# A change to a kernel

A Trainium2 kernel in raw Bass. Each change is traced through the code before it is run; then its result is given, and at the end why.

## The inputs

From the reference program:

~~~python
D_MODEL = 2048
BATCH = 1
SEQ = 256
DEPTH = 1
MEM_LEN = 256
MEM_HEADS = 4
MEM_HEAD_DIM = D_MODEL // MEM_HEADS
SC_W = D_MODEL // 4
SC_K = 3
RW_HEAD_DIM = 64
RW_W = D_MODEL // 4
RW_HEADS = RW_W // RW_HEAD_DIM
RW_LORA_W = 96
RW_LORA_A = 96
RW_LORA_G = 256
RW_DECAY_SCALE = math.exp(-0.5)
RW_LN_EPS = 64e-5
RET_HEADS = 4
RET_DK = 128
RET_DV = 2 * RET_DK
RET_CHUNK = 128
RET_LN_EPS = 1e-5
NSA_HEADS = 8
NSA_KV_HEADS = 2
NSA_DH = 64
NSA_GROUP = NSA_HEADS // NSA_KV_HEADS
CMP_LEN = 32
CMP_STRIDE = 16
CMP_HIDDEN = 256
SEL_BLOCK = 64
SEL_TOP = 16
WINDOW = 512
Q_BLOCK = 128
FFN_DIM = 5632
FFN_K = 3
ROPE_THETA = 10000.0
EPS = 1e-6
N_BRANCH = 4
SC_SIZES = (SC_W, SC_W, SC_W)
RW_SIZES = (RW_W, RW_W, RW_W, RW_LORA_W, RW_LORA_A, RW_LORA_G)
RET_SIZES = (RET_HEADS * RET_DK, RET_HEADS * RET_DK, RET_HEADS * RET_DV, RET_HEADS * RET_DV)
NSA_SIZES = (NSA_HEADS * NSA_DH,) + (NSA_KV_HEADS * NSA_DH,) * 6 + (NSA_HEADS * 3,)
GATE_SIZES = (D_MODEL,) * N_BRANCH
~~~

The reference program's inputs, by name, type and shape:

~~~text
x: float32 [1, 256, 2048]
mem: float32 [1, 256, 2048]
positions: int32 [1, 256]
ln_mix_pre: float32 [1, 2048]
ln_mix_post: float32 [1, 2048]
ln_mem_q: float32 [1, 2048]
ln_mem_kv: float32 [1, 2048]
ln_mem_post: float32 [1, 2048]
ln_ffn_pre: float32 [1, 2048]
ln_ffn_post: float32 [1, 2048]
w_in: float32 [1, 2048, 16088]
sc_conv: float32 [1, 3, 512]
rw_mu: float32 [1, 1984]
rw_w0: float32 [1, 512]
rw_w2: float32 [1, 96, 512]
rw_a0: float32 [1, 512]
rw_a2: float32 [1, 96, 512]
rw_g2: float32 [1, 256, 512]
rw_k_k: float32 [1, 512]
rw_k_a: float32 [1, 512]
rw_r_k: float32 [1, 8, 64]
rw_lnx_g: float32 [1, 512]
rw_lnx_b: float32 [1, 512]
nsa_cmp_pos: float32 [1, 2, 32, 64]
nsa_cmp_w1: float32 [1, 2, 2048, 256]
nsa_cmp_w2: float32 [1, 2, 256, 64]
w_branch: float32 [1, 2560, 2048]
w_out: float32 [1, 2048, 2048]
mem_wq: float32 [1, 2048, 2048]
mem_wkv: float32 [1, 2048, 4096]
mem_wo: float32 [1, 2048, 2048]
ffn_w_up: float32 [1, 2048, 11264]
ffn_conv_w: float32 [1, 3, 11264]
ffn_conv_b: float32 [1, 11264]
ffn_w_down: float32 [1, 5632, 2048]
~~~

## The kernel

This version passes the check below. Parts that the changes do not touch are left out, as marked.

~~~python
import math
from contextlib import ExitStack
import numpy as np
import concourse.bass as bass
from concourse import mybir
D = 2048
T = 256
P = 128
KT = D // P
MEM_HEADS, MEM_DH = 4, 512
RW_TILES, RW_CH = 4, 64
NCH = T // RW_CH
# ... lines 13 to 15 left out
NCMP = (T - 32) // 16 + 1
# ... lines 17 to 23 left out
def constant_columns():
    p = np.arange(P)
    i = np.arange(P)[None, :]
    cols = {}
# ... lines 28 to 32 left out
    rot = np.zeros((P, P))
# ... lines 34 to 36 left out
    cols["rot64"] = rot
    cols["ones64"] = (p[:, None] // 64 == i // 64).astype(float)
    cols["ones128"] = np.ones((P, P))
    for g in range(2):
        cols[f"dup{g}"] = (p[:, None] == 64 * g + i % 64).astype(float)
    s, t = (p % 64)[:, None], np.arange(64)[None, :]
    cols["strict"] = (s < t).astype(float)
    cols["incl"] = (s <= t).astype(float)
    for n in range(6):
        b = 1 << n
# ... lines 47 to 52 stand in the diff
    cols["cmp_neg"] = np.where(seen, 0.0, NEG)
    cols["cmp_seen"] = seen.astype(float)
    cols["inv_ret"] = (1.0 / 10000.0 ** np.linspace(0.0, 1.0, 64))[p % 64][:, None]
    cols["inv_nsa"] = (10000.0 ** (-np.arange(0, 64, 2) / 64.0))[p % 32][:, None]
    return cols
def decay_table():
    d = np.arange(T)[None, :] - np.arange(P)[:, None]
    out = []
    for h in range(RET_HEADS):
        lg = math.log(1.0 - 2.0 ** (-5.0 - h))
        dec = np.where(d >= 0, np.exp(np.maximum(d, 0) * lg), 0.0) * 128 ** -0.5
        out += [dec, dec[:, :P]]
    return np.concatenate(out, 1).astype(np.float32)
def build_constants():
    cols = constant_columns()
# ... lines 68 to 71 left out
    return np.concatenate([v for v in cols.values()], 1).astype(np.float32), at
# ... lines 73 to 76 left out
VEC_AT = {}
for _n, _c in VEC:
    VEC_AT[_n] = (sum(c for _, c in VEC[:len(VEC_AT)]), _c)
NVEC = sum(c for _, c in VEC)
GROUPS, GROUP_CHUNKS = 4, 21
MIX = ([("rw", i) for i in (4, 5, 6, 7, 0, 1, 2, 3, 8, 9, 10, 11)] + [("zw", 0), ("za", 0), ("rw", 12), ("rw", 13)]
       + [("sc", i) for i in range(12)] + [("kv", i) for i in range(6)] + [("cmp", i) for i in range(4)]
       + [("q", i) for i in range(4)]
       + [("rq", i) for i in range(4)] + [("rk", i) for i in range(4)] + [("rv", i) for i in range(8)]
       + [("rg", i) for i in range(8)])
M_GATES = len(MIX)
for _g in range(GROUPS):
    MIX += [("gate", 16 * _g + i) for i in range(16)] + [("br", 5 * _g + i) for i in range(5)]
NMIX = len(MIX)
# ... lines 91 to 97 stand in the diff
          (14, 16, P, ("rw", 13)))
SCALED = [("shift", 0), ("shift", 1), ("shift", 2), ("shift", 3), ("shift", 4), ("sc", 0), ("sc", 1), ("sc", 2), ("sc", 3),
          ("kv", 0), ("kv", 1), ("q", 0), ("rq", 0), ("rk", 0), ("rg", 0), ("rg", 1)]
SCALED = {key: n + 1 for n, key in enumerate(SCALED)}
def split_at(m, h):
    return 2 * m + h + 1 if m >= 2 else 2 * h + m + 1
M_WOUT = NMIX
# ... lines 105 to 119 left out
def program(nc, A, const_dram, decay_dram, const_at, out):
    f32, i32 = mybir.dt.float32, mybir.dt.int32
    ALU, ACT, AX = mybir.AluOpType, mybir.ActivationFunctionType, mybir.AxisListType
    MUL, ADD, SUB, MAX, MIN = ALU.mult, ALU.add, ALU.subtract, ALU.max, ALU.min
    ctx = ExitStack()
    with ctx:
        def sb(name, shape, dt=f32):
            return ctx.enter_context(nc.sbuf_tensor(name, shape, dt))
        sems = {}
        def sem(name):
            if name not in sems:
                sems[name] = ctx.enter_context(nc.semaphore(name))
            return sems[name]
# ... lines 133 to 145 left out
        def partr(a, *dims):
            return part(a, *dims, dt=mybir.dt.float32r)
        raw = part(0, 2, 2, 8, P)
        wsplit = [partr(8192, 2, 8, P), partr(10240, 2, 8, P), partr(4096, 2, 8, P), partr(6144, 2, 8, P)]
        H = partr(12288, KT, 2 * T)
        trig = part(20480, 2, 2, T)
        cross = part(21504, 2, T)
        gsig = part(22016, T)
        arena = part(22272, 27600)
        def cc(name):
            a, n = const_at[name]
            return cst[:, a:a + n]
        def vv(name, i=0, n=1, rows=P):
            a, _ = VEC_AT[name]
            return vec[0:rows, a + i:a + i + n]
        def slab(a, n, t=None):
            ap = arena[:, a:a + n]
            return ap if t is None else ap.rearrange("p (i t) -> p i t", t=t)
        bank = ctx.enter_context(nc.psum_tensor("bank", [P, 2, 512], f32))
        big = bank[:, :, 0:T]
        sm = ctx.enter_context(nc.psum_tensor("sm", [P, 6, 512], f32))
        A0 = 22272
# ... lines 168 to 173 left out
        sA = [slab(1024 * i, 1024) for i in range(4)]
        sB = [slab(8208 + 1024 * i, 1024) for i in range(4)]
        QR = slab(12304, 2048).rearrange("p (g two t) -> p g two t", two=2, t=64)
        sD = [slab(14352 + 1024 * i, 1024) for i in range(2)]
        sE = [slab(16400 + 1024 * i, 1024) for i in range(3)]
        scb = slab(19472, 1536).rearrange("p (b s t) -> p b s t", b=2, t=T)
        sct = slab(21008, 256)
        kvr = slab(21264, 1536, T)
        qn = slab(23056, 1024, T)
        kx = slab(24080, 2048).rearrange("p (b g h t) -> p b g h t", b=2, g=2, h=2)
        lora = slab(24080, 2048, 512)
        obr_sc = slab(26128, 1024, T)
        cw2k, cw2v = slab(27152, 256, P), slab(27408, 128, 64)
        vtok = slab(6160, 512).rearrange("p (b s c) -> p b s c", b=2, s=2)
        hidV = slab(6672, 256).rearrange("p (k g h c) -> p k g h c", k=2, g=2, h=2)
        vcx = slab(6928, 256, P)[0:64]
# ... lines 190 to 195 stand in the diff
        aa = slab(21264, 1024)
        gl, kk, tmp, bonus = sB
        Bd, Cd = sD
        Zr, Zk, Zv, Zl = [slab(4112 + 1024 * i, 1024) for i in range(4)]
# ... lines 200 to 207 left out
        hidK = small[:, 80:140].rearrange("p (k c) -> p k c", k=2)
# ... lines 209 to 220 left out
        rv = slab(12304, 2048).rearrange("p (s c) -> p s c", s=2)
# ... lines 222 to 254 left out
        def y_done(quad, n):
            return (sem("half_used"), 2 * (M_DOWN + 11 * quad + 10) + 2) if n else (sem("y_mm"), quad + 1)
        block = ctx.enter_context(nc.Block())
        @block.sync
        def _(sp):
            def load_x(q):
                sp.dma_start(xT[:, 4 * q:4 * q + 4, :], A["xT"][:, 4 * q:4 * q + 4, :]).then_inc(sem(f"x_loaded{q}"), 16)
            hl, split = [sem(f"half_loaded{i}") for i in range(4)], sem("lo_done")
            def load(m, w, at):
                cols = w.shape[1]
# ... lines 265 to 299 left out
            for j in range(KT):
                load(M_WOUT + j, A["w_out"][j], one)
                if j == 1:
                    sp.wait_ge(sem("half_used"), 2 * (M_WOUT - 3) + 2)
                    sp.dma_start(memn, A["memT"]).then_inc(sem("mem_loaded"), 16)
                if j == 3:
                    sp.wait_ge(sem("half_used"), 2 * (M_WOUT - 3) + 2)
# ... lines 307 to 322 left out
        def _(pe):
            outd, half_used, lo_done = sem("chunk_out"), sem("half_used"), sem("lo_done")
            def columns_of(pair, s):
                return bank[:, s, :] if pair == 0 else sm[:, 2 * pair - 2 + s, :]
            def token_half(n, h, s, x, k0, dst, first, last):
                w = wsplit[(2 * n + h) % 4].rearrange("p l k c -> p l (k c)").rearrange("p l (k c) -> p l k c", c=4 * P)
                pe.wait_ge(lo_done, 2 * n + h + 1)
                for j in range(2):
                    k = k0 + 2 * h + j
                    xh, xl = x[:, k, s * P:(s + 1) * P], x[:, k, T + s * P:T + (s + 1) * P]
                    pe.matmul(dst, xh, w[:, 0, j, :], start=first and h == 0 and j == 0, stop=False,
                              skip_group_check=True)
                    pe.matmul(dst, xh, w[:, 1, j, :], start=False, stop=False, skip_group_check=True)
                    mm = pe.matmul(dst, xl, w[:, 0, j, :], start=False, stop=last and h == 1 and j == 1,
                                   skip_group_check=True)
                return mm
            def retention_values(n, step):
# ... lines 340 to 345 left out
                for h, s in order:
                    if c == 0 and h == 0:
                        pe.wait_ge(outd, first - 1 + 4 * quad + s)
                    mm = token_half(n, h, s, H, 4 * c, bank[:, s, :], c == 0, c == 3)
                    if s == 1:
                        mm.then_inc(half_used, 1)
                    elif c == 3 and h == 1:
                        mm.then_inc(sem("rv_first"), 1)
            def gate_half(n, h):
                g, i = divmod(MIX[n][1], 16)
                unit, c = divmod(i, 4)
                for s in range(2):
                    if c == 0 and h == 0:
                        if g == 0 and unit == 0:
                            pe.wait_ge(outd, M_GATES - 1 + s)
# ... lines 361 to 369 left out
                mm.then_inc(half_used, 1)
            def branch_half(n, h):
                g, b = divmod(MIX[n][1], 5)
# ... lines 373 to 379 left out
                mm.then_inc(half_used, 1)
            def merged_turned(g):
                pe.wait_ge(sem("merged"), g + 1)
                for k in range(4):
                    for s in range(2):
                        c = k % 2 * T + s * P
# ... lines 386 to 391 stand in the diff
                    retention_values(n, h)
                    return
                if what == "gate":
                    gate_half(n, h)
                    return
# ... lines 397 to 406 stand in the diff
                for term in ("high", "low") if h == 0 else ("low", "high"):
# ... lines 408 to 422 stand in the diff
                w = wsplit[2 * n + q // 2]
                for k in range(4 * q, 4 * q + 4):
                    pe.matmul(bank[:, n, :], w[:, 0, k % 8, :], H[:, k, :], start=k == 0, stop=False, skip_group_check=True)
            def first_low(n, h):
                pe.wait_ge(lo_done, split_at(n, h))
                for k in range(8 * h, 8 * h + 8):
                    mm = pe.matmul(bank[:, n, T:2 * T], wsplit[2 * n + h][:, 1, k % 8, :], H[:, k, 0:T], start=False,
                                   stop=h == 1 and k == 15, skip_group_check=True)
                return mm
            at_half = [4]
            def go(n, h=0):
                while at_half[0] < 2 * n + h:
                    mix_half(*divmod(at_half[0], 2))
# ... lines 436 to 564 left out
            def nsa_dup():
                pe.wait_ge(sem("scaled"), SCALED["kv", 0])
# ... lines 567 to 570 left out
                mm.then_inc(sem("nsa_dup_mm"), 1)
            def nsa_rot_k():
                pe.wait_ge(sem("scaled"), SCALED["kv", 1])
# ... lines 574 to 591 left out
            def nsa_cmp_out():
                pe.wait_ge(sem("nsa_hid"), 1)
# ... lines 594 to 604 left out
            def nsa_rot_kc():
                pe.wait_ge(sem("nsa_ready"), 2)
                pe.matmul(sm[:, 4, 64:94], cc("rot64"), kc0, start=True, stop=True).then_inc(sem("nsa_rope_mm"), 1)
# ... lines 608 to 647 left out
            def unit_pv(u):
# ... lines 649 to 656 left out
                for h in range(2):
# ... lines 658 to 660 left out
                    mm = pe.matmul(sm[r, 4 + q % 2, P:T], vtok[:, b, 1, 64 * g:64 * g + 64],
                                   pT[:, 512 + h * P:512 + (h + 1) * P], start=False, stop=False,
                                   skip_group_check=True)
                if b == 1:
                    mm = pe.matmul(sm[:, 4 + q % 2, 0:T], vcx[:, g, :], pcT[:, q, :], start=False, stop=True,
                                   skip_group_check=True)
# ... lines 667 to 695 left out
            for q in range(4):
# ... lines 697 to 699 left out
                if q == 1:
                    first_low(0, 0).then_inc(half_used, 1)
            first_low(0, 1).then_inc(half_used, 1)
            first_low(1, 0).then_inc(half_used, 1)
            first_low(1, 1).then_inc(half_used, 1)
# ... lines 705 to 769 left out
            rw_chunk_b(2)
            go(37, 1)
            rw_chunk_c(2)
            go(38)
# ... lines 774 to 779 stand in the diff
            nsa_cmp_out()
            go(40)
            rw_mean()
            go(40, 1)
# ... lines 784 to 825 left out
            def low_products(m, h, at, x, k0, n, dst, stop):
                pe.wait_ge(lo_done, at(2, 2 * m + h + 1))
# ... lines 828 to 832 left out
            def products(m, at, x0, k0, n0, x1, k1, n1, dst, start=True, stop=True, split=None):
# ... lines 834 to 836 left out
                low_products(m, 0, at, x0, k0, n0, dst, False).then_inc(half_used, 1)
# ... lines 838 to 840 left out
                high_products(m, 1, at, x1, k1, n1, dst, False, stop).then_inc(half_used, 1)
# ... lines 842 to 847 left out
            def quarter(m, q, x):
                w, o, b = wsplit[(2 * m + q // 2) % 4], q % 2 * 4, bank[:, m % 2, :]
                pe.wait_ge(lo_done, 2 * m + q // 2 + 1)
# ... lines 851 to 856 left out
            def two_chunks(m, x, ready, base, between):
                pe.wait_ge(prod_out, m - R_OFF - 1)
                pe.wait_ge(ready, base + 2)
                half(m, 0, x, start=True).then_inc(half_used, 1)
# ... lines 861 to 868 left out
                quarter(m, 3, x).then_inc(half_used, 1)
                quarter(m + 1, 3, x).then_inc(half_used, 2)
# ... lines 871 to 874 left out
            def y_norm(value):
                pe.wait_ge(sem("y_acc"), value)
                pe.matmul(sm[:, 5, 0:T], cc("ones128"), acc, start=True, stop=True).then_inc(sem("norm_mm"), 1)
# ... lines 878 to 890 left out
            def values_half(quad, c, h, s):
# ... lines 892 to 895 left out
                pe.wait_ge(lo_done, 2 * m + h + 1)
# ... lines 897 to 903 left out
                if s != V_FIRST:
                    mm.then_inc(half_used, 1)
# ... lines 906 to 958 left out
            pe.matmul(sm[:, 5, 0:T], cc("ones128"), sq[:, 1, :], start=False, stop=True).then_inc(sem("norm_mm"), 1)
            for q in range(4):
                pe.wait_ge(sem("stream_split"), 12 + q + 1)
                for c in range(2):
# ... lines 963 to 965 left out
                    if q % 2 == 0:
                        pe.wait_ge(lo_done, 2 * m + q // 2 + 1)
                    w = wsplit[(2 * m + q // 2) % 4]
                    for k in range(4 * q, 4 * q + 4):
                        pe.matmul(bank[:, m % 2, :], w[:, 0, k % 8, :], X1[:, k, :], start=k == 0, stop=False,
                                  skip_group_check=True)
# ... lines 972 to 974 left out
                    if q == 1 and c == 0:
                        mm.then_inc(half_used, 1)
                    elif q == 3:
                        mm.then_inc(half_used, 1 + c)
# ... lines 979 to 986 left out
            def down_half(quad, c, h, s):
# ... lines 988 to 999 left out
                pe.wait_ge(lo_done, 2 * m + h + 1)
# ... lines 1001 to 1006 left out
                if s != FIRST:
                    mm.then_inc(half_used, 1)
# ... lines 1009 to 1023 left out
        def _(act):
            outd = sem("chunk_out")
            act.sem_inc(sem("prod_out"), 2)
            act.dma_start(vec[:, :], A["vec"]).then_inc(sem("gains_loaded"), 16)
            cp, idt = ACT.Copy, ACT.Identity
# ... lines 1029 to 1035 left out
            half_loaded, half_used = [sem(f"half_loaded{i}") for i in range(4)], sem("half_used")
            one = lambda k, v: v
            def high(m, h, at, n=8):
                act.wait_ge(half_loaded[2 * (m % 2) + h], at(8, 16 * (m // 2 + 1)))
                if m >= 2:
                    act.wait_ge(half_used, at(2, 2 * m + h - 3))
                act.activation(wsplit[(2 * m + h) % 4][:, 0, 0:n, :], raw[:, m % 2, h, 0:n, :], cp)                    .then_inc(sem("hi_done"), 1)
            def x_high(q):
                act.wait_ge(sem(f"x_loaded{q}"), 16)
                for k in range(4 * q, 4 * q + 4):
                    act.activation(H[:, k, 0:T], xT[:, k, :], cp, scale=vv("ln_mix_pre", k)).then_inc(sem("hsplit_high"), 1)
# ... lines 1047 to 1053 left out
            x_high(3)
            for q in range(4):
                act.activation(sq0[:, 4 * q:4 * q + 4, :], xT[:, 4 * q:4 * q + 4, :], ACT.Square) \
                   .then_inc(sem("x_sq"), 1)
# ... lines 1058 to 1064 stand in the diff
                    g, unit = i // 16, i // 4 % 4
                    if g == 0 and unit == 3:
                        act.wait_ge(sem("obr_split"), 1)
                    elif unit == 0:
                        act.wait_ge(sem("merged"), g)
                    for s in range(2):
                        z = bank[:, s, :] if unit == 0 else sm[:, 2 * unit - 2 + s, :]
# ... lines 1072 to 1082 stand in the diff
                    k, z = divmod(at_half[0], 2)
                    at_half[0] += 1
                    if z == 0:
                        if k:
                            high(k + 1, 1, one)
                    else:
                        high(k + 2, 0, one)
                        mix_cross(k)
            def trig_sin():
                act.wait_ge(sem("trig_arg"), 1)
# ... lines 1093 to 1125 left out
            def rw_gout():
                act.wait_ge(sem("rw_g_mm"), 1)
                act.activation(gl, sm[:, 0:2, :].rearrange("p b t -> p (b t)"), cp).then_inc(sem("rw_g_out"), 1)
            def wide(b, w=64):
                return sm[:, b:b + 2, :].rearrange("p b (g t) -> p (b g) t", t=w)
            def rw_v_out():
                act.wait_ge(sem("rw_s_mm"), 4)
                act.activation(g16(Vt), wide(2), cp).then_inc(sem("rw_v_out"), 1)
            def rw_c_out():
                act.wait_ge(sem("rw_s_mm"), 6)
                act.activation(g16(Ct), wide(2), cp).then_inc(sem("rw_s4_out"), 1)
# ... lines 1137 to 1139 left out
            def rw_rhs_out(c):
                act.wait_ge(sem("rw_rhs_mm"), c + 1)
                act.activation(q2(X0), quad(0, 0), cp).then_inc(sem("rw_rhs_out"), 1)
# ... lines 1143 to 1154 left out
            def nsa_kx():
                act.wait_ge(sem("zeroed"), 5)
                act.wait_ge(sem("nsa_dupk_mm"), 1)
                for h in range(2):
                    r = slice(64 * h, 64 * h + 64)
                    for b in range(2):
                        mm = act.activation(kx[r, b, :, h, :], sm[r, 4 + b, :].rearrange("p (g t) -> p g t", g=2), cp)
                mm.then_inc(sem("nsa_kx"), 1)
            def nsa_vt():
                act.wait_ge(sem("nsa_vtok_mm"), 1)
                act.activation(vtok.rearrange("p b s c -> p (b s c)"), sm[:, 4, :], cp).then_inc(sem("nsa_vtok"), 1)
            def nsa_vcx():
                act.wait_ge(sem("zeroed"), 7)
                act.wait_ge(sem("nsa_cmp_mm"), 2)
                for h in range(2):
                    r = slice(32 * h, 32 * h + 32)
                    mm = act.activation(vcx[r, :, 64 * h:64 * h + 64],
# ... lines 1172 to 1181 stand in the diff
                   .then_inc(sem("blk_high"), 1)
            def nsa_cmp_exp():
                act.wait_ge(sem("nsa_cmp_arg"), 1)
                act.activation(esc, esc, ACT.Exp, scale=NSA_SCALE).then_inc(sem("nsa_cmp_e"), 1)
            def nsa_pcT():
                act.wait_ge(sem("nsa_cmpT_mm"), 1)
                act.activation(pcT, sm[0:64, 4:6, :].rearrange("p b (q t) -> p (b q) t", t=T), cp) \
                   .then_inc(sem("nsa_pcT"), 1)
# ... lines 1190 to 1200 left out
            def unit_pT(u):
# ... lines 1202 to 1205 left out
                act.activation(pT[:, 512:768], sm[:, 3, 0:256], cp).then_inc(sem("nsa_pT"), 1)
                if u % 2 == 0 and u:
                    unit_o(u // 2 - 1)
            def unit_o(q):
                act.wait_ge(sem("nsa_pv_mm"), 2 * q + 2)
                act.activation(obr_nsa[:, q, :], sm[:, 4 + q % 2, 0:T], cp).then_inc(sem("nsa_o"), 1)
            def obr_high(src, n, x, name, need):
                act.wait_ge(sem(name), need)
                act.activation(X2[:, x:x + n, 0:T], src, cp).then_inc(sem("obr_high"), 1)
# ... lines 1215 to 1313 left out
            def cross_out(m, at, b):
                act.wait_ge(half_used, at(2, 2 * m + 2))
                act.activation(cross[:, b, :], bank[:, b, T:2 * T], cp).then_inc(sem("cross_out"), 1)
# ... lines 1317 to 1365 left out
            def turned(h):
                act.wait_ge(sem("ma_T_mm"), h + 1)
                act.activation(pmT[:, h % 2].rearrange("p s t -> p (s t)"), sm[:, 2, :], cp).then_inc(sem("ma_pT"), 1)
# ... lines 1369 to 1372 left out
            def values_out(quad, n):
# ... lines 1374 to 1376 left out
                else:
                    act.wait_ge(half_used, 2 * (M_MV + 4 * quad + 3) + 2)
# ... lines 1379 to 1402 left out
            def y_weighted(k):
                act.activation(yT[:, k, :], yT[:, k, :], cp, scale=vv("ln_mem_post", k)).then_inc(sem("y_weighted"), 1)
# ... lines 1405 to 1413 left out
            for q in range(4):
                act.wait_ge(sem("res_ready"), 4 + q + 1)
                for k in range(4 * q, 4 * q + 4):
                    act.activation(X1[:, k, 0:T], res[:, k, :], cp, scale=vv("ln_ffn_pre", k)).then_inc(sem("res_high"), 1)
                act.activation(msq[:, 4 * q:4 * q + 4, :], res[:, 4 * q:4 * q + 4, :], ACT.Square).then_inc(sem("res_sq"), 1)
            w2, b0 = VEC_AT["ffn_conv_w"][0] + 176, VEC_AT["ffn_conv_b"][0]
            def ffn_group(i, first, g, head):
                def inner_high(p):
                    act.wait_ge(sem("ffn_product"), i * PAIR_STEP + (2 * first + p + 1))
                    gt = slice(p, p + 1) if head else bass.ds(i * PAIR_STEP + p, 1)
                    act.activation(g[:, gt, 0:T], gtmp.unsqueeze(1), cp).then_inc(sem("g_high"), 1)
# ... lines 1425 to 1431 left out
                def gelu(p):
                    act.wait_ge(sem("ffn_tap"), at(2, 2 * (4 * first + 2 * p + 1)))
                    act.activation(ub[:, p % 2, 0, :], ub[:, p % 2, 0, :], ACT.Gelu_apprx_tanh).then_inc(sem("ffn_act"), 1)
# ... lines 1435 to 1474 left out
            def residual_scaled(n):
# ... lines 1476 to 1480 left out
                act.activation(x, x, cp, scale=root5c[:, s:s + 1]).then_inc(sem("res_T"), 1)
# ... lines 1482 to 1500 left out
        def _(pool):
# ... lines 1502 to 1508 left out
            pool.memset(kcx, 0.0).then_inc(sem("zeroed"), 1)
            pool.memset(zp[:, :, 0:1], 0.0).then_inc(sem("zeroed"), 1)
            pool.memset(seg, 1.0).then_inc(sem("zeroed"), 1)
            pool.wait_ge(sem("zeroed"), 3)
            pool.memset(g16(seg)[:, :, 0:1], 0.0).then_inc(sem("zeroed"), 1)
            def difference(m):
                a, b, rows, last = SHIFTS[m]
                pool.wait_ge(sem("scaled"), SCALED["shift", m])
                pool.tensor_tensor(Z[0:rows, a:b, :], zp[0:rows, a:b, 0:256], zp[0:rows, a:b, 1:257], SUB) \
# ... lines 1518 to 1526 left out
            pool.wait_ge(sem("rw_exps"), 2)
            pool.tensor_tensor(Bd, Bd, cs, MUL)
            pool.wait_ge(sem("rw_cum"), 4)
            pool.tensor_tensor(Cd, Zk, cs, MUL).then_inc(sem("rw_bc"), 1)
            pool.wait_ge(sem("rw_g_mm"), 1)
            pool.memset(kx, 0.0).then_inc(sem("zeroed"), 1)
            def short_conv(i):
                b, c, x, t = [scb[:, i % 2, s, :] for s in range(3)] + [sct]
                w = [vv("sc_conv", 4 * j + i) for j in range(3)]
                pool.wait_ge(sem("scaled"), SCALED["sc", i])
                link(pool.tensor_tensor(c, c, x, MUL))
                link(pool.tensor_scalar(x, c, w[2], None, MUL))
                link(pool.tensor_scalar(t, c, w[1], None, MUL))
                link(pool.tensor_tensor(x[:, 1:], x[:, 1:], t[:, :T - 1], ADD))
                link(pool.tensor_scalar(t, c, w[0], None, MUL))
                link(pool.tensor_tensor(x[:, 2:], x[:, 2:], t[:, :T - 2], ADD))
                pool.tensor_tensor(obr_sc[:, i, :], x, b, MUL).then_inc(sem("sc_done"), 1)
            for i in range(4):
                short_conv(i)
            pool.wait_ge(sem("sc_done"), 4)
            pool.sem_inc(sem("branches"), 1)
            pool.wait_ge(sem("rw_s_mm"), 4)
            pool.memset(slab(6672, 256), 0.0).then_inc(sem("zeroed"), 1)
            pool.memset(vcx, 0.0).then_inc(sem("zeroed"), 1)
            pool.wait_ge(sem("nsa_hid"), 1)
            pool.tensor_copy(hidV[:, :, :, 1, :].rearrange("p k g c -> p (k g) c"),
                             hidV[:, :, :, 0, :].rearrange("p k g c -> p (k g) c")).then_inc(sem("nsa_hidV"), 1)
# ... lines 1554 to 1608 left out
        def _(dve):
# ... lines 1610 to 1621 left out
            def scaled_quarter(dst, src, q, name, done, n):
                for k in range(4 * q, 4 * q + 4):
                    mm = stt(dst[:, k, :], src[:, k, :], vv(name, k), rstd[:, :], MUL, MUL)
                mark(mm, done, n)
            one = lambda k, v: v
            def low(m, h, at, n=8):
                dve.wait_ge(sem("hi_done"), at(2, split_at(m, h)))
                w = wsplit[(2 * m + h) % 4]
                tt(w[:, 1, 0:n, :], raw[:, m % 2, h, 0:n, :], w[:, 0, 0:n, :].bitcast(f32), SUB).then_inc(sem("lo_done"), 1)
            def token_shift(m):
                a, b, rows, _ = SHIFTS[m]
                dve.wait_ge(sem("rw_diff"), m + 1)
                for i in range(a, b):
                    mm = stt(Z[0:rows, i, :], Z[0:rows, i, :], vv("rw_mu", i, rows=rows), zp[0:rows, i, 1:257], MUL, ADD)
# ... lines 1636 to 1642 stand in the diff
                        dve.wait_ge(sem("rw_y_mm"), NCH)
                    for s in range(2):
                        if s == 0:
                            dve.wait_ge(sem("rv_first"), i // 4 + 1)
                        else:
                            dve.wait_ge(sem("half_used"), 2 * n + 2)
                        ts(rv[:, s, i // 4 * 512:i // 4 * 512 + 512], bank[:, s, :], rcol[:, s:s + 1], None, MUL) \
                            .then_inc(sem("chunk_out"), 1 if s else 3)
                    return
                if what == "br":
                    branch_product(n)
                    return
                dve.wait_ge(sem("mix_cross"), CROSSED[n])
                rows, s, c = P, bank[:, n % 2, 0:T], cross[:, n % 2, :]
                if what == "rw":
                    d = zp[:, i if i < 12 else i + 2, 1:257]
                elif what == "zw":
                    d, rows = zp[:, 12, 1:257], 96
                elif what == "za":
                    d, rows = zp[:, 13, 1:257], 120
                elif what == "sc":
                    if i >= 6 and i % 3 == 0:
                        dve.wait_ge(sem("sc_done"), i // 3 - 1)
# ... lines 1666 to 1680 stand in the diff
                    d = rqk[:, i, :]
                elif what == "rk":
                    d = rqk[:, 4 + i, :]
                else:
# ... lines 1685 to 1687 left out
                tt(d[0:rows], s[0:rows], c[0:rows], ADD).then_inc(sem("chunk_out"), 1)
            def branch_product(n):
                g, b = divmod(MIX[n][1], 5)
                unit = BRANCH_OF[b]
                dve.wait_ge(sem("half_used"), 2 * n + 2)
                dve.wait_ge(sem("gate_out"), 8 * g + 2 * unit + 2)
                z = bank[:, :, :] if unit == 0 else sm[:, 2 * unit - 2:2 * unit, :]
# ... lines 1695 to 1698 left out
            def merged_low(g):
                dve.wait_ge(sem("stream_high"), g + 1)
                tt(X1[:, 4 * g:4 * g + 4, T:2 * T], sm[:, 4:6, :].rearrange("p b (k t) -> p (b k) t", t=T),
                   X1[:, 4 * g:4 * g + 4, 0:T].bitcast(f32), SUB).then_inc(sem("stream_split"), 1)
# ... lines 1703 to 1721 left out
            def scaled(key, last, x, n):
                dve.wait_ge(sem("chunk_out"), AT[last] + 1)
                tt(x, x, bc(rstd[0:x.shape[0], :], n), MUL).then_inc(sem("scaled"), 1)
            def scaled_shift(m):
                a, b, _, last = SHIFTS[m]
                if m == 3:
                    dve.wait_ge(sem("chunk_out"), AT[last] + 1)
# ... lines 1729 to 1809 left out
            dve.wait_ge(sem("zeroed"), 4)
# ... lines 1811 to 1869 left out
            def level2(n):
                dve.wait_ge(sem("rw_p2_mm"), 2 * n - 1)
                mm = tt(g16(Xm), g16(Xm), wide(2), SUB)
                if n < 5:
                    dve.wait_ge(sem("rw_p2_mm"), 2 * n)
                    mm = tt(g16(Zm), g16(Zm), wide(0), SUB)
                mark(mm, "rw_x_ready", n + 1)
            def nsa_blocks(kv):
                dve.wait_ge(sem("nsa_dup_mm"), 1)
                src = sm[:, 4 + kv, :].rearrange("p (g c l o) -> p g c l o", g=2, l=8, o=2)
                for o in range(2):
                    r = slice(64 * o, 64 * o + 64)
                    for hi in range(2):
                        for g in range(2):
                            pos = vv("cmp_pos", 16 * kv + 8 * hi, 8)[r]
                            mm = tt(blk[r, kv, 8 * hi:8 * hi + 8, g, :],
                                    src[r, g, hi:hi + NCMP, :, o].rearrange("p c l -> p l c"),
                                    bl(pos, NCMP), ADD)
                mm.then_inc(sem("nsa_blk"), 1)
            def blk_low(kv):
                dve.wait_ge(sem("blk_high"), kv + 1)
                tt(blk2[:, 1, 480 * kv:480 * kv + 480], blk[:, kv].rearrange("p i g c -> p (i g c)"),
                   blk2[:, 0, 480 * kv:480 * kv + 480].bitcast(f32), SUB).then_inc(sem("blk_low"), 1)
            def u_out(c):
                dve.wait_ge(sem("rw_u_mm"), c + 1)
                dve.tensor_copy(q2(U), sm[:, 2:4, 0:128]).then_inc(sem("rw_u_out"), 1)
            q2 = lambda a: a.rearrange("p (b t) -> p b t", b=2)
            wc = WC.rearrange("p (i c) -> p i c", c=4)
            def state(c):
                dve.wait_ge(sem("rw_ds_mm"), c + 1)
# ... lines 1900 to 2050 left out
            def rw_output(step):
# ... lines 2052 to 2058 left out
                elif step == 2:
                    mark(tt(obr_rw, s4(Yc), s4(gl), MUL), "rw_yc", 3)
                    dve.sem_inc(sem("branches"), 1)
# ... lines 2062 to 2118 left out
            dve.sem_inc(sem("branches"), 2)
# ... lines 2120 to 2123 left out
            def ma_low(h):
                s = slice(4 * h, 4 * h + 4)
                dve.wait_ge(sem("ma_o_high"), h + 1)
                tt(X2[:, s, T:2 * T], sm[:, 3:5, :].rearrange("p b (k t) -> p (b k) t", t=T),
                   X2[:, s, 0:T].bitcast(f32), SUB).then_inc(sem("ma_o"), 1)
            def add_cross(dst, number, b):
                dve.wait_ge(sem("cross_out"), number)
                tt(dst, bank[:, b:b + 1, 0:T], cross[:, b:b + 1, :], ADD).then_inc(sem("prod_out"), 1)
            def crossed(m):
                return m - R_OFF - 1 - (KT if m >= M_WQ else 0)
            def low_quarter(dst, src, q, need, first, done):
                s = slice(4 * q, 4 * q + 4)
                dve.wait_ge(sem(need), first + q)
                tt(dst[:, s, T:2 * T], src[:, s, :], dst[:, s, 0:T].bitcast(f32), SUB).then_inc(sem(done), 1)
# ... lines 2138 to 2286 left out
            def residual_turned(n):
                b, t = divmod(n, 4)
                dst = resT[32 * t:32 * t + 32].rearrange("p s (k b c) -> p b s k c", b=4, c=32)[:, b]
                src = res[32 * b:32 * b + 32].rearrange("p k (s t c) -> p t s k c", s=2, c=32)[:, t]
                dve.transpose(dst, src).then_inc(sem("res_turned"), 1)
# ... lines 2292 to 2329 left out
def tiles(w, m=P):
    k = w.shape[0] // P
    return w.reshape(k, P, w.shape[1] // m, m).transpose(2, 1, 0, 3).reshape(w.shape[1] // m, P, k * m)
# ... lines 2333 to 2337 left out
def layout(x):
# ... lines 2339 to 2343 left out
    a["memT"] = x["mem"][0].T.reshape(KT, P, T).transpose(1, 0, 2)
    a["positions"] = x["positions"]
    a["w_rw"] = np.concatenate([tiles(w_in[:, RW:RW + 1536]), tiles(w_in[:, RW + 1728:RW + 1984])])
    za = np.concatenate([w_in[:, RW + 1632:RW + 1728], w_in[:, NSA + 1280:NSA + 1304], np.zeros((D, 8), np.float32)], 1)
    a["w_zwa"] = np.concatenate([tiles(w_in[:, RW + 1536:RW + 1664]), tiles(za)])
    sc = tiles(w_in[:, :1536])
    a["w_sc"] = sc.reshape(3, 4, P, -1).transpose(1, 0, 2, 3).reshape(12, P, -1)
    a["w_nq"] = tiles(w_in[:, NSA:NSA + 512])
    a["w_kv"] = tiles(w_in[:, NSA + 512:NSA + 1280])
    a["w_rq"] = tiles(w_in[:, RET:RET + 512])
    a["w_rk"] = tiles(w_in[:, RET + 512:RET + 1024])
    a["w_rv"] = wide(w_in[:, RET + 1024:RET + 2048])
    a["w_rg"] = tiles(w_in[:, RET + 2048:RET + 3072])
# ... lines 2357 to 2363 stand in the diff
    a["lora_g"] = x["rw_g2"][0].reshape(2, P, 512).transpose(1, 0, 2)
    a["w_out"], a["w_q"], a["w_o"] = [tiles(x[k][0]) for k in ("w_out", "mem_wq", "mem_wo")]
    a["w_mk"] = tiles(x["mem_wkv"][0][:, :D])
    a["w_mv"] = wide(x["mem_wkv"][0][:, D:])
    up = tiles(x["ffn_w_up"][0])
    a["w_up"] = up.reshape(2, FT, P, -1).transpose(1, 0, 2, 3).reshape(2 * FT, P, -1)
# ... lines 2370 to 2375 left out
    parts["rw_mu"] = columns(np.concatenate([mu[:1632], z(32), mu[1632:1728], z(32), mu[1728:]]))
# ... lines 2377 to 2397 left out
~~~

## The check

Each version is built for the chip and then run in the instruction-level simulator with its race detector on. The run must end, and the outputs must be finite and agree with the reference within bounds. A version can fail by a data race, a semaphore race, a deadlock, NaN or inf, wrong values, a read of memory that it has not written, or a refusal by the build. The simulator fills memory that was never written with NaN and refuses most reads of bytes that still belong to an earlier tile. The race detector takes semaphore waits and drains, with what follows from them, as order. Queue order serves between TensorE's matmuls and transposes, except in the row-tile case below; on another engine it does not order a compute instruction's write after an earlier compute instruction's read, whatever the distance. It also counts as data races, when nothing orders them, two engines on one PSUM bank and 32-partition quadrant, reads included; two matmuls from different row tiles of one tiling mode into one bank and quadrant; and two Pool instructions in which different Q7 cores both read or both write the same 16 partitions, the cores being counted from each operand's start partition. A wait on an engine's compute instruction covers its earlier compute instructions. Most reads of SBUF or PSUM bytes last written under another tensor's name are refused, padding included.

## Change 1, to the kernel above

~~~diff
--- before.py
+++ after.py
@@ -47,6 +47,7 @@
         cols[f"up{n}"] = ((s // (2 * b) == t // (2 * b)) & (s // b % 2 == 0) & (t // b % 2 == 1)).astype(float)
     cols["low0"] = ((s // 2 == t // 2) & (s % 2 == 1) & (t % 2 == 0)).astype(float)
     cols["eye64"] = (s == t).astype(float)
+    cols["add30"] = (p[:, None] % 64 == np.arange(30)[None, :]).astype(float)
     cols["causal"] = np.where(i <= p[:, None], 0.0, NEG)
     c = np.arange(NCMP)[None, :]
     seen = np.concatenate([(16 * c + 31 <= 128 * k + p[:, None]) for k in range(2)], 1)
@@ -91,7 +92,7 @@
 AT = {}
 for _n, _c in enumerate(MIX):
     AT[_c] = _n
-CROSSED = [sum(what not in ("rv", "gate", "br") for what, _ in MIX[:n + 1]) for n in range(NMIX)]
+CROSSED = [sum(what not in ("rv", "gate", "br", "cmp") for what, _ in MIX[:n + 1]) for n in range(NMIX)]
 BRANCH_OF = (0, 1, 2, 2, 3)
 BRANCH_X = (8, 12, 0, 4, 16)
 SHIFTS = ((4, 8, P, ("rw", 7)), (0, 4, P, ("rw", 3)), (8, 12, P, ("rw", 11)), (12, 14, 96, ("za", 0)),
@@ -190,6 +191,7 @@
         blk = slab(18448, 960).rearrange("p (k i g c) -> p k i g c", k=2, i=16, g=2)
         blk2 = partr(A0 + 15376, 2, 3072)
         decay = slab(16400, 1536, 384)
+        hidY = slab(19472, 1024, 512)
         s4 = lambda a: a.rearrange("p (i t) -> p i t", t=T)
         g16 = lambda a: a.rearrange("p (g t) -> p g t", t=64)
         sig, cs, dW = sA[0:3]
@@ -386,6 +388,28 @@
                         mm = pe.transpose(sm[:, 4 + k // 2, c:c + P], merged[:, s, (4 * g + k) * P:(4 * g + k + 1) * P],
                                           cc("ident"))
                 mm.then_inc(sem("merged_T"), 1)
+            def compressed(n, h):
+                kv, c = divmod(MIX[n][1], 2)
+                w = wsplit[(2 * n + h) % 4].rearrange("p l k c -> p l (k c)").rearrange("p l (k c) -> p l k c", c=2 * P)
+                if c == 0 and h == 0:
+                    pe.wait_ge(outd, AT["cmp", 0] - 1 + kv)
+                    pe.wait_ge(sem("blk_low"), kv + 1)
+                pe.wait_ge(lo_done, 2 * n + h + 1)
+                for j in range(4):
+                    k = 8 * c + 4 * h + j
+                    a = (16 * kv + k) * 30
+                    mm = pe.matmul(bank[:, (AT["cmp", 0] + kv) % 2, :], blk2[:, :, a:a + 64], w[:, :, j, :], start=k == 0,
+                                   stop=k == 15, skip_group_check=True)
+                mm.then_inc(half_used, 1)
+            def compressed_sums():
+                for kv in range(2):
+                    pe.wait_ge(sem("hid_out"), kv + 1)
+                    for t in range(2):
+                        for l in range(2):
+                            mm = pe.matmul(sm[:, 5, 256 + 60 * kv + 30 * t:286 + 60 * kv + 30 * t],
+                                           hidY[:, kv, 256 * l + P * t:256 * l + P * t + P], cc("add30"),
+                                           start=l == 0, stop=l == 1)
+                mm.then_inc(sem("hid_mm"), 1)
             def mix_half(n, h):
                 what = MIX[n][0]
                 if what == "rv":
@@ -397,10 +421,11 @@
                 if what == "br":
                     branch_half(n, h)
                     return
+                if what == "cmp":
+                    compressed(n, h)
+                    return
                 if h == 0 and n >= 2:
                     pe.wait_ge(outd, n - 1)
-                if h == 0 and what == "cmp":
-                    pe.wait_ge(sem("blk_low"), MIX[n][1] // 2 + 1)
                 b = bank[:, n % 2, :]
                 w = wsplit[(2 * n + h) % 4]
                 pe.wait_ge(sem("hi_done"), 2 * n + h + 1)
@@ -408,15 +433,12 @@
                     if term == "low":
                         pe.wait_ge(lo_done, 2 * n + h + 1)
                     for k in range(8):
-                        c = (MIX[n][1] // 2 * 16 + 8 * h + k) * 30
                         if term == "high":
-                            dst, x = (b[:, 0:60], blk2[:, :, c:c + 30]) if what == "cmp" else (b, H[:, 8 * h + k, :])
-                            mm = pe.matmul(dst, w[:, 0, k, :], x, start=h == 0 and k == 0, stop=h == 1 and k == 7,
+                            mm = pe.matmul(b, w[:, 0, k, :], H[:, 8 * h + k, :], start=h == 0 and k == 0,
+                                           stop=h == 1 and k == 7, skip_group_check=True)
+                        else:
+                            mm = pe.matmul(b[:, T:2 * T], w[:, 1, k, :], H[:, 8 * h + k, 0:T], start=False, stop=False,
                                            skip_group_check=True)
-                        else:
-                            dst, x = (b[:, 30:60], blk2[:, 0, c:c + 30]) if what == "cmp" \
-                                else (b[:, T:2 * T], H[:, 8 * h + k, 0:T])
-                            mm = pe.matmul(dst, w[:, 1, k, :], x, start=False, stop=False, skip_group_check=True)
                 mm.then_inc(half_used, 1)
             def first_high(n, q):
                 pe.wait_ge(sem("hi_done"), split_at(n, q // 2))
@@ -774,6 +796,7 @@
             rw_chunk_a(3)
             go(38, 1)
             rw_chunk_b(3)
+            compressed_sums()
             go(39)
             rw_chunk_c(3)
             go(39, 1)
@@ -1058,7 +1081,7 @@
             act.dma_start(cst[:, :], const_dram).then_inc(sem("consts_loaded"), 16)
             def mix_cross(n):
                 what, i = MIX[n]
-                if what in ("rv", "br") or what == "gate" and i % 4 < 3:
+                if what in ("rv", "br", "cmp") or what == "gate" and i % 4 < 3:
                     return
                 act.wait_ge(half_used, 2 * n + 2)
                 if what == "gate":
@@ -1072,11 +1095,7 @@
                         act.activation(gts[:, unit, s, :], z, ACT.Sigmoid, scale=rcol[:, s:s + 1]) \
                            .then_inc(sem("gate_out"), 1)
                     return
-                if what == "cmp":
-                    s, d = bank[:, n % 2, 30:60], cross[:, n % 2, 0:30]
-                else:
-                    s, d = bank[:, n % 2, T:2 * T], cross[:, n % 2, :]
-                act.activation(d, s, cp).then_inc(sem("mix_cross"), 1)
+                act.activation(cross[:, n % 2, :], bank[:, n % 2, T:2 * T], cp).then_inc(sem("mix_cross"), 1)
             at_half = [0]
             def go(n, h=0):
                 while at_half[0] < 2 * n + h:
@@ -1172,10 +1191,14 @@
                                         sm[r, 5, 0:128].rearrange("p (g t) -> p g t", g=2), cp)
                 mm.then_inc(sem("nsa_vcx"), 1)
             def nsa_hid():
-                act.wait_ge(outd, AT[("cmp", 3)] + 1)
-                act.activation(hidK, hidK, ACT.Gelu_apprx_tanh)
-                v = hidV[:, :, :, 0, 0:NCMP]
-                act.activation(v, v, ACT.Gelu_apprx_tanh).then_inc(sem("nsa_hid"), 1)
+                act.wait_ge(sem("zeroed"), 7)
+                act.wait_ge(sem("hid_mm"), 1)
+                act.activation(hidK.rearrange("p k c -> p (k c)"), sm[:, 5, 256:316], ACT.Gelu_apprx_tanh)
+                for k in range(2):
+                    mm = act.activation(hidV[:, k, :, 0, 0:NCMP],
+                                        sm[:, 5, 316 + 30 * k:346 + 30 * k].rearrange("p (g c) -> p g c", g=2),
+                                        ACT.Gelu_apprx_tanh)
+                mm.then_inc(sem("nsa_hid"), 1)
             def blk_high(kv):
                 act.wait_ge(sem("nsa_blk"), kv + 1)
                 act.activation(blk2[:, 0, 480 * kv:480 * kv + 480], blk[:, kv].rearrange("p i g c -> p (i g c)"), cp) \
@@ -1636,7 +1659,16 @@
                 mm.then_inc(sem("rw_mixed"), 1)
             def evict(n):
                 what, i = MIX[n]
-                if what == "gate" or what == "rv" and i % 4 < 3 or what == "br" and i % 5 == 2:
+                if what == "gate" or what == "rv" and i % 4 < 3 or what == "br" and i % 5 == 2 \
+                        or what == "cmp" and i % 2 == 0:
+                    return
+                if what == "cmp":
+                    kv = i // 2
+                    dve.wait_ge(sem("half_used"), 2 * n + 2)
+                    dve.wait_ge(sem("sc_done"), 4)
+                    dve.tensor_copy(hidY[:, kv, :], bank[:, (AT["cmp", 0] + kv) % 2, :]).then_inc(sem("hid_out"), 1)
+                    dve.wait_ge(sem("hid_out"), kv + 1)
+                    dve.sem_inc(sem("chunk_out"), 1 if kv else 3)
                     return
                 if what == "rv":
                     if i == 3:
@@ -1666,15 +1698,6 @@
                     d = scb[:, i // 3 % 2, i % 3, :]
                 elif what == "kv":
                     d = kvr[:, i, :]
-                elif what == "cmp":
-                    kv, ht = divmod(i, 2)
-                    if kv:
-                        dve.wait_ge(sem("zeroed"), 7)
-                    s, c = bank[:, n % 2, 0:30], cross[:, n % 2, 0:30]
-                    d = hidK[:, ht, :]
-                    if kv:
-                        s, c = [v.rearrange("p (g c) -> p g c", g=2) for v in (s, c)]
-                        d = hidV[:, ht, :, 0, 0:NCMP]
                 elif what == "q":
                     d = qn[:, i, :]
                 elif what == "rq":
@@ -2357,7 +2380,7 @@
     gates = np.stack([wide(w_in[:, GATE + j * D:GATE + (j + 1) * D]) for j in range(4)])
     a["w_gate"] = gates.reshape(4, 4, 4, P, 16 * P).transpose(1, 0, 2, 3, 4).reshape(64, P, 16 * P)
     a["w_br"] = wide(x["w_branch"][0])
-    a["w_cmp1"] = np.concatenate([tiles(x["nsa_cmp_w1"][0, k]) for k in range(2)])
+    a["w_cmp1"] = x["nsa_cmp_w1"][0].reshape(4, 8, P, 2 * P).transpose(0, 2, 1, 3).reshape(4, P, 16 * P)
     w2 = x["nsa_cmp_w2"][0].reshape(2, 2, P, 64).transpose(2, 0, 1, 3)
     a["w_cmp2"] = np.concatenate([np.concatenate([w2, w2], -1)[:, 0].reshape(P, 2 * P), w2[:, 1].reshape(P, P)], 1)
     a["lora_wa"] = np.stack([x["rw_w2"][0], x["rw_a2"][0]], 1)
~~~

### Trace

**1. The hunks.**
- Constants: `add30`, 30 more columns of `cst`.
- `CROSSED` stops counting "cmp".
- `hidY`, a view of arena 19472..20496.
- PE: `compressed` (banks `bank[:, 0/1]`, `blk2`, `wsplit`) and `compressed_sums` (`sm` bank 5, columns 256..376, `hid_mm`). The "cmp" branches leave `mix_half`, and the call goes after `rw_chunk_b(3)`.
- ACT: `mix_cross` returns for "cmp". `nsa_hid` reads PSUM and waits `zeroed` 7 and `hid_mm` 1.
- DVE: `evict` copies two banks to `hidY`, incrementing `hid_out`, then `chunk_out` by 3 and 1.
- Host: `w_cmp1` relaid.

**2. Chunk numbers.** `MIX` holds 12 + 4 rw/z chunks (0..15), sc 16..27, kv 28..33, cmp 34..37, q 38..41. So `AT["cmp",0]` is 34 and kv selects bank 0 or 1.

**3. Weight layout.** `reshape(4, 8, P, 2 * P).transpose(0, 2, 1, 3)` gives chunk 2kv+c the k-tiles 8c..8c+7, each 256 columns wide. A half is 1024 floats, four tiles. In `compressed`, `w` is [P,2,4,256] and `k = 8 * c + 4 * h + j`: 0..3, 4..7, 8..11, 12..15 over the halves. These agree, and `a = (16 * kv + k) * 30` is the old block index.

**4. The matmul.** The stationary operand `blk2[:, :, a:a + 64]` has 2x64 = 128 columns. The moving `w[:, :, j, :]` has 2x256 = 512, and the output is one bank. Row 64l+c, column 256l'+ch holds part l of x times part l' of w, so summing over l and l' gives the full product. Partitions come from dim 0 in each operand, and 512 fp32 fills exactly one bank, the Trainium skill's limit in "PSUM — Partial Sum Buffer". `start` is true only at k=0, so n=34 and n=35 form one group.

**5. Are columns beyond the 30 valid bytes?** For kv=1, k=15, a=930 and the slice ends at 994. `blk2` is written only to 960. Plane 0 columns 960..994 are arena 16336..16370, inside `sD[1]` (15376..16400), which is `Cd`; Pool writes it whole with `pool.tensor_tensor(Cd, Zk, cs, MUL)`. Plane 1 columns are arena 19408..19442, inside `sE[2]` (18448..19472), whose writers are left out. As `blk` lies on the same slab from 18448, that slab has been released. `hidY` starts at 19472, beyond 19442. These values reach only rows with p%64 >= 30, and `add30` multiplies those rows by zero. In the sums finite leftovers vanish; a NaN would not, and the check may refuse even finite ones, as bytes last written under another tensor's name. The printed lines show a finite source for one plane and leave the other to unseen lines.

**6. Does kv=0 read kv=1's blocks too early?** At k=14 the slice is 420..484 and at k=15 it is 450..514, so half (35,1) reads columns 480..514, which `blk_high(1)` and `blk_low(1)` write. The explicit wait is only `blk_low` >= 1. The half also waits `lo_done` 72, which covers every DVE instruction issued before `low(35,1)`. Both kv parts come from the single `nsa_dup_mm`, available after the first kv chunks. Whether `blk_low(1)` precedes `low(35,1)` on DVE is in left-out lines. An order is plausible but not shown, so this stays the main exposure to a race.

**7. Bank reuse and `chunk_out`.** n=34 waits 33, so chunk 32 has left bank 0. n=36 waits `AT - 1 + 1` = 34, so chunk 33 has left bank 1. `evict(35)` raises 34 to 37 and `evict(37)` raises 37 to 38. n=38 (bank 0) waits 37 and n=39 (bank 1) waits 38, each met by its own bank's copy. `dve.wait_ge(sem("hid_out"), kv + 1)` stands before the sequencer-side `sem_inc`, so the increment cannot overtake the copy. That matters because the skill's PSUM page says a sequencer instruction does not wait for completion by itself.

**8. Cross counts.** ACT and DVE both skip four chunks. For n=38, cross slot 0 was last read by `evict(32)`, ordered through `outd` 37 and `half_used`. Slot 1 follows likewise with chunk 33.

**9. `hidY` over `scb`.** The overlap is the first 1024 floats of `scb` (19472..21008). `dve.wait_ge(sem("sc_done"), 4)` covers all Pool accesses of the short convolutions, and each `short_conv` waited for DVE's `scaled`. The old users are finished. PE reads after `hid_out` 1 and 2.

**10. The sums.** Each group is l=0 with start, then l=1 with stop, closed before the next begins. A later `start` clears bits and leaves data. Outputs are 256, 286, 316 and 346, each 30 wide, ending at 376. `hidK` takes 256..316 as (t,c); `hidV[:, k]` takes 316+30k as (g,c), 2x15. Shapes agree. Both matmul inputs are plain fp32 in SBUF.

**11. Who else is in `sm` bank 5?** Earlier readers are `nsa_blocks` and `nsa_kx`. The first is upstream of `hid_out` through `blk_low`. The second is on ACT, and its place before the cmp weights is unseen. The next writer shown, `nsa_cmp_out`, waits `nsa_hid`, which covers ACT's new reads. The printed `rw_u` and rhs readers use banks 0..3.

**12. Can the new waits lock?** PE now waits for `evict(37)` before half (38,1) and `rw_chunk_c(3)`; formerly half (39,0) was the first such wait. `evict(37)` needs half (37,1), finished before `rw_chunk_c(2)`, and `sc_done` 4, which Pool reaches without cmp. ACT's `nsa_hid` waits for PE past `rw_chunk_b(3)`. If it stood before `rw_rhs_out(3)`, and chunk b needs that output, the two would lock; ACT's order is left out. The old `nsa_hid` needed `mix_cross(37)`, so ACT had already issued `high(38, 0)` and the intervening half is fed.

**13. Removed wait.** DVE's `zeroed` 7 protected `hidV`; ACT, its new writer, now waits for that value. Pool copies after `nsa_hid`. ACT's write of `hidK` follows DVE through `hid_out` and `hid_mm`.

**14. Space.** `cst` grows by 120 bytes per partition; the total cannot be formed here.

**15. Weighing.** No printed line produces a certain fault. The possible ones are the kv=0 overread of columns 480..514, then ACT's order around `nsa_hid`, then the leftovers past column 960: a NaN in the plane at 19408, and in both planes bytes last written under another tensor's name. The riskiest new access is that overread, and the line that would close it is `pe.wait_ge(lo_done, 2 * n + h + 1)`, provided `blk_low(1)` is issued before `low(35,1)`. Counts, banks and layout all agree, so the forecast is a pass, with a data race as the likeliest alternative.

Verdict before the run: it passes the check (chance of passing: 69 in 100).

### Result

The version was refused by the build.

~~~text
AssertionError: matmul: the stationary operand (lhsT) lowers to [[6144, 128], [3072, 2], [1, 64]], which must be a [K, M] pattern with exactly one free dimension (got 3 dims including the partition dim); slice or rearrange lhsT so its free dims merge (the compiler back end: "RHS AP can only have one free dimension")
  line 778, in _: go(34, 1)
  line 457, in go: mix_half(*divmod(at_half[0], 2))
  line 425, in mix_half: compressed(n, h)
  line 401, in compressed: mm = pe.matmul(bank[:, (AT["cmp", 0] + kv) % 2, :], blk2[:, :, a:a + 64], w[:, :, j, :], start=k == 0,
~~~

## Trying a fix

The message refuses the stationary operand of the matmul in `compressed`, reached from `go(34, 1)`. `blk2[:, :, a:a + 64]` lowers to a partition step of 6144, two planes 3072 apart and 64 elements of step 1; the planes would have to lie 64 apart to merge. Step 4 missed that limit, and `L2` and `M2` (`sE[0]` and `sE[1]`), which `rw_chunk_a` and `rw_chunk_c` still read, lie between the planes, so they cannot simply be interleaved. A repair needs one matmul per plane, accumulating into the same 30 rows, with copy and sums kept to those rows. The change also adds the semaphores `hid_out` and `hid_mm`, and the build's pool runs empty behind them, at `dve_step`. `chunk_out` can mark the copies itself, at 37 and 38. `nsa_dup_mm`, likely raised once, since both `nsa_blocks` wait for 1, can mark the sums with its second count.

~~~diff
--- before.py
+++ after.py
@@ -399,16 +399,17 @@
                     k = 8 * c + 4 * h + j
                     a = (16 * kv + k) * 30
-                    mm = pe.matmul(bank[:, (AT["cmp", 0] + kv) % 2, :], blk2[:, :, a:a + 64], w[:, :, j, :], start=k == 0,
-                                   stop=k == 15, skip_group_check=True)
+                    for l in range(2):
+                        mm = pe.matmul(bank[0:30, (AT["cmp", 0] + kv) % 2, :], blk2[:, l, a:a + 30], w[:, :, j, :],
+                                       start=k == 0 and l == 0, stop=k == 15 and l == 1, skip_group_check=True)
                 mm.then_inc(half_used, 1)
             def compressed_sums():
                 for kv in range(2):
-                    pe.wait_ge(sem("hid_out"), kv + 1)
+                    pe.wait_ge(outd, AT["cmp", 3] + kv)
                     for t in range(2):
                         for l in range(2):
                             mm = pe.matmul(sm[:, 5, 256 + 60 * kv + 30 * t:286 + 60 * kv + 30 * t],
-                                           hidY[:, kv, 256 * l + P * t:256 * l + P * t + P], cc("add30"),
+                                           hidY[0:30, kv, 256 * l + P * t:256 * l + P * t + P], cc("add30")[0:30],
                                            start=l == 0, stop=l == 1)
-                mm.then_inc(sem("hid_mm"), 1)
+                mm.then_inc(sem("nsa_dup_mm"), 1)
             def mix_half(n, h):
                 what = MIX[n][0]
@@ -1193,5 +1194,5 @@
             def nsa_hid():
                 act.wait_ge(sem("zeroed"), 7)
-                act.wait_ge(sem("hid_mm"), 1)
+                act.wait_ge(sem("nsa_dup_mm"), 2)
                 act.activation(hidK.rearrange("p k c -> p (k c)"), sm[:, 5, 256:316], ACT.Gelu_apprx_tanh)
                 for k in range(2):
@@ -1667,7 +1668,6 @@
                     dve.wait_ge(sem("half_used"), 2 * n + 2)
                     dve.wait_ge(sem("sc_done"), 4)
-                    dve.tensor_copy(hidY[:, kv, :], bank[:, (AT["cmp", 0] + kv) % 2, :]).then_inc(sem("hid_out"), 1)
-                    dve.wait_ge(sem("hid_out"), kv + 1)
-                    dve.sem_inc(sem("chunk_out"), 1 if kv else 3)
+                    dve.tensor_copy(hidY[0:30, kv, :], bank[0:30, (AT["cmp", 0] + kv) % 2, :]) \
+                        .then_inc(sem("chunk_out"), 1 if kv else 3)
                     return
                 if what == "rv":
~~~

Each stationary operand has one free dim, reads of `blk2` end at column 960, and no semaphore name is added to the passing kernel's. The copies raise `chunk_out` on completion as the "rv" copies do. The second `nsa_dup_mm` count follows the first on PE, with `blk_low` between. Open risks are the unseen call count of `nsa_dup`, the place of `nsa_hid` on ACT, other users of `sm` bank 5 and the space total. A pass is more likely than not. Chance of passing: 64 in 100.

The patched version passed the check.

The run confirms that the build takes `blk2[:, l, a:a + 30]` and that the check passes; the patched version was not run on a chip. The patch cures the fault but gives up the 128-column stationary operand: 64 matmuls, not 32. "A repair needs one matmul per plane" is stronger than what is shown. A layout with the two planes of each block side by side, 60 columns per block, would also give one free dimension. It takes 1,920 columns for the 32 blocks, while `scb` has 1,536 and `hidY` lies in them; whether other room is free stands in left-out lines. No printed message shows the shortage at `dve_step`, and `nsa_dup_mm` raised once was a guess. That count, the place of `nsa_hid` on ACT and the other users of `sm` bank 5 rest on left-out lines; the pass speaks for them, but the printed code does not show them.

## Why change 1 failed

The builder's message gives the rule: the stationary operand must have exactly one free dimension. It does not object to the moving operand `w[:, :, j, :]`, which has two. Before the change `blk2[:, :, c:c + 30]` was the moving operand, with `w[:, 0, k, :]` as stationary, a single run. The swap of roles took that protection away.

On a chip. The build refuses this version, so no program exists and nothing reaches a chip.

The trace in hindsight. Step 4 went wrong. It says of `blk2[:, :, a:a + 64]` that it "has 2x64 = 128 columns" and adds "Partitions come from dim 0 in each operand". The column count was checked; that the columns form one free dimension was not, although the printed `partr(A0 + 15376, 2, 3072)` shows how far apart the planes lie.

Step 5 left the NaN question open for columns past 960, and step 6 the overread of kv=1's blocks. Both are absent from the patched version: its last slices end at 480 for kv=0 and at 960 for kv=1, and the copy and the sums use rows 0 to 29. Whether either would have failed is not run.

Step 12 also misplaces a half: it says that half (37,1) is "finished before `rw_chunk_c(2)`", but `go(37, 1)` stops after half (37,0), and `go(38)`, which stands after `rw_chunk_c(2)`, issues half (37,1). That half still precedes `compressed_sums()`, and the slip has no part in the refusal. Step 15's "No printed line produces a certain fault" is false because of the miss in step 4.

To carry over. When a change swaps the operands of a matmul, write out the new stationary operand's step and count pairs and check that its free dimensions merge into one; a right column count does not show it.
